# A change to a kernel

A Trainium2 kernel in raw Bass. Each change is traced through the code before it is run; then its result is given, and at the end why.

## The inputs

From the reference program:

~~~python
D_MODEL = 1024
BATCH = 1
SEQ = 256
DEPTH = 2
N_A_LAYERS = DEPTH // 2
N_B_LAYERS = DEPTH - N_A_LAYERS
POOL_WINDOWS = (2, 4, 8, 16)
N_POOL_GROUPS = len(POOL_WINDOWS)
POOL_GROUP = D_MODEL // N_POOL_GROUPS
HEAD_DIM = 128
N_HEADS = D_MODEL // HEAD_DIM
MOBA_BLOCK = 256
MOBA_TOPK = 3
Q_CHUNK = 64
D_FF = ((8 * D_MODEL // 3 + 255) // 256) * 256
ROPE_THETA = 10000.0
EPS = 1e-6
N_SUBLAYERS = 3
N_MOD = 3 * N_SUBLAYERS
MACARON_WEIGHT = 0.5
DEPTH_2 = 1
CHUNK = 64
Q_BLOCK = 128
SSM_WIDTH = 1024
SSM_GROUP = 16
SSM_GROUPS = SSM_WIDTH // SSM_GROUP
SSM_STATE = 64
DT_MIN = 1e-3
DT_MAX = 1e-1
MLA_HEADS = 16
QK_NOPE = 64
QK_ROPE = 32
V_HEAD = 64
Q_LORA = 256
KV_LORA = 256
MLA_WIDTH = MLA_HEADS * V_HEAD
ROPE_BASE = 10000.0
IN_SPLITS = (SSM_WIDTH, SSM_WIDTH, Q_LORA, KV_LORA, QK_ROPE, MLA_WIDTH, D_MODEL, D_MODEL)
IN_WIDTH = sum(IN_SPLITS)
_drawn_inputs = setup_inputs
def setup_inputs(seed=0):
    out = dict(first_inputs(seed))
    for name, value in second_inputs(seed + 1).items():
        if name != "x":
            out[name + "_2"] = value
    return out
def setup_inputs(seed=0):
    import zlib
    import numpy as np
    out = dict(_drawn_inputs(seed))
    spreads = {}
    factors = {'kv_norm': 5.585,
     'k_norm': 8.0,
     'q_norm': 8.0,
     'b_ada_2': 5.838,
     'g_pre_2': 8.0,
     'ssm_log_dt_2': 31.88,
     'ssm_a_re_2': 64.0,
     'ssm_a_im_2': 24.328,
     'ssm_b_re_2': 36.48,
     'ssm_b_im_2': 36.208,
     'ssm_c_re_2': 35.024,
     'ssm_c_im_2': 37.456,
     'b_glu_2': 64.0,
     'g_q_norm_2': 8.0,
     'g_kv_norm_2': 8.0,
     'g_post_2': 64.0}
    for name, (base, spread) in spreads.items():
        noise = np.random.default_rng([zlib.crc32(name.encode()), seed]).standard_normal(out[name].shape)
        drawn = base * np.exp(spread * noise) if base else spread * noise
        out[name] = __import__('jax').numpy.asarray(drawn.astype(out[name].dtype))
    for name, factor in factors.items():
        out[name] = (out[name] * factor).astype(out[name].dtype)
    return out
~~~

## The kernel

This version passes the check below. Parts that the changes do not touch are left out, as marked.

~~~python
from contextlib import ExitStack
import numpy as np
import concourse.bass as bass
from concourse import mybir
F32 = mybir.dt.float32
F32R = mybir.dt.float32r
I32 = mybir.dt.int32
ALU = mybir.AluOpType
ACT = mybir.ActivationFunctionType
AX = mybir.AxisListType.X
P = 128
D = 1024
KT = D // P
T = 256
# ... lines 15 to 20 left out
PHASES = [("ffn0", 66), ("pool", 2), ("ffn1", 66), ("kv", 16), ("ffn2", 66), ("q", 8), ("o", 8), ("ffn3", 66),
          ("lat", 4), ("kr", 1), ("u", 6), ("qup", 4), ("kvup", 4), ("u2", 2), ("zm", 8), ("glm", 8), ("brm", 8),
# ... lines 23 to 37 left out
LATE_ACC = {_b: (_f, _n) for _f, _blocks in enumerate(LATER[:3]) for _n, _b in enumerate(_blocks)}
# ... lines 39 to 41 left out
TILES = [("ffn0", 22, "d"), ("pool", 8, "d"), ("ffn1", 22, "d"), ("k", 8, "a"), ("ffn2", 22, "d"),
         ("ffn3", 22, "d"), ("lat", 4, "a"), ("kr", 1, "a"),
         ("u", 6, "a"), ("qup", 8, "a"), ("kvup", 12, "a"), ("u2", 2, "a"), ("att2+zm", 16, "x"), ("glm", 8, "a"),
# ... lines 45 to 49 left out
TILE_UNITS = {"pool": None, "k": ("kv", 0, 1), "qup": ("qup", 0, 2), "kvup": ("kvup", 0, 3)}
FINISHED, _parts = {}, 0
for _name, _n, _who in TILES:
# ... lines 53 to 55 left out
    for _k in range(_n):
        if _name == "att2+zm":
            if _k % 2 == 0:
                _parts += 1
            FINISHED[TILE[_name] + _k] = ("used", UNIT["zm"] + _k // 2 + 1) if _k % 2 else ("part", _parts)
# ... lines 61 to 69 left out
for _name, _n in [("c", 8), ("c2", 8), ("logdt", 32), ("lr", 32), ("li", 32), ("bias", N_MOD), ("norm_g", 48),
                  ("pool_scale", 8), ("kv_norm", 8), ("k_norm", 1), ("q_norm", 1), ("g_pre", 8), ("ssm_d", 8),
                  ("b_glu", 16), ("g_q", 2), ("g_kv", 2), ("g_post", 8)]:
# ... lines 73 to 82 left out
NCH = T // STEP
# ... lines 84 to 91 left out
def zm_tile(n):
    return TILE["att2+zm"] + 2 * n + 1
def att2_tile(g):
    return TILE["att2+zm"] + 2 * g
# ... lines 96 to 99 left out
def build_program(nc, stream, gstream, vecs_d, cons_d, mask2_d, band_d, xin, pos_d, ssm_bw, ssm_bn, ssm_c, out):
    with ExitStack() as ctx:
# ... lines 102 to 117 left out
        rh = sb("rh", [P, 2 * T])
# ... lines 119 to 128 left out
        arena = sb("arena", [P, 24064])
# ... lines 130 to 156 left out
        ym, zm = region(8, [KT, 2, T])[:, :, 0], region(8, [KT, 2, T])[:, :, 1]
        lat_raw, lat_sq, lat_n = region(8, [4, T]), region(12, [4, T]), region(56, [4, T])
        kr_buf = region(72, [2, T])
        rope2 = rope_tab[0:QK_2, 0:2]
        ang = rope_tab[:, 2:4]
# ... lines 162 to 169 left out
        u2, ba2, toep = region(0, [32, NCH]), region(24, [32, 2, 64]), region(64, [32, 64])
# ... lines 171 to 213 left out
        k_made, k_stored, tt_clear, tt_in = sem("k_made"), sem("k_stored"), sem("tt_clear"), sem("tt_in")
# ... lines 215 to 223 left out
        csilu_done, ang_done, sin_done = sem("csilu_done"), sem("ang_done"), sem("sin_done")
# ... lines 225 to 235 left out
        af_done, ah_done, al_done = sem("af_done"), sem("ah_done"), sem("al_done")
        lsq_done, lsum_done, lrt_done = sem("lsq_done"), sem("lsum_done"), sem("lrt_done")
        krot_done, kr_done, kb_done = sem("krot_done"), sem("kr_done"), sem("kb_done")
# ... lines 239 to 263 left out
        def vec(name, a=0, n=1):
            return vecs[:, VEC[name] + a:VEC[name] + a + n]
# ... lines 266 to 290 left out
        def products(pe, outs, pairs, start=True, stop=True, **kw):
            last = None
            for n, (lh, ll, rh, rl) in enumerate(pairs):
                first, end = start and n == 0, stop and n == len(pairs) - 1
                nc.tensor.matmul(outs, lh, rh, start=first, stop=False, **kw)
                nc.tensor.matmul(outs, lh, rl, start=False, stop=False, **kw)
                last = nc.tensor.matmul(outs, ll, rh, start=False, stop=end, **kw)
# ... lines 298 to 302 left out
        def _(sp):
# ... lines 304 to 307 left out
            def units(name, n):
                for u in range(UNIT[name], UNIT[name] + n):
                    load_unit(sp, u, u % LAND)
# ... lines 311 to 323 left out
            for f in range(4):
# ... lines 325 to 332 left out
                for reps, vector in SEGMENTS[f]:
# ... lines 334 to 337 left out
                            for s in range(3):
                                load_unit(sp, u + 3 * m + s, (u + 3 * m + s) % LAND, i)
                    u += 12 * reps
                    b += 2 * reps if vector else 0
                    if f == 3 and vector == "silu":
                        sp.wait_ge(a_copied, 1)
                        for r in range(2):
                            sp.dma_start(a_dram.rearrange("j (g r n) -> j g r n", g=2, r=2)[:, :, r],
                                         rh[0:32, r * P:(r + 1) * P].rearrange("p (g n) -> p g n", g=2)
                                         ).then_inc(a_stored, 16)
                        sp.wait_ge(masked1, HEADS_1)
                        sp.dma_start(bw.rearrange("p f r n -> p f (r n)"),
                                     ssm_bw.rearrange("f c m -> c f m")).then_inc(bw_in, 16)
                        sp.wait_ge(ah_done, HEADS_1)
                        sp.dma_start(c_raw, ssm_c).then_inc(c_in, 16)
                        sp.wait_ge(a_stored, 16 * 2)
                        powers = a_dram.rearrange("(f j) (g m) -> j g f m", j=4, g=2)
                        for g in range(8):
                            sp.dma_start(a_rep[16 * g:16 * g + 16].rearrange("p f r n -> p f (r n)"),
                                         powers[g // 2, g % 2].unsqueeze(0).to_broadcast(
                                             [16, KT, P])).then_inc(a_in, 16)
                if f == 3:
                    sp.wait_ge(g_done, N_G)
                    sp.dma_start(bn, ssm_bn).then_inc(bn_in, 16)
                load_unit(sp, u, u % LAND)
                if f == 0:
                    g_load(G_POOL)
                    units("pool", 2)
                elif f == 1:
                    units("kv", 16)
                elif f == 2:
                    units("q", 8)
                    units("o", 8)
            sp.wait_ge(masked1, HEADS_1)
            sp.dma_start(con("mask", 2 * T), mask2_d).then_inc(mask_in, 16)
            units("lat", 4)
            units("kr", 1)
            for k in range(STEP - 1):
                sp.wait_ge(w_made, k + 1)
# ... lines 377 to 385 stand in the diff
            for g in range(2):
# ... lines 387 to 395 stand in the diff
                load_unit(sp, u, u % LAND)
            sp.wait_ge(u_stored, 16)
            u_rows = u_dram.rearrange("f (j g p) (t c) -> g t p (f j) c", j=4, g=2, t=STEP)
            for g in range(2):
                for t in range(STEP):
                    r = 64 * g + 16 * t
                    sp.dma_start(u2[r:r + 16], u_rows[g, t]).then_inc(u_in, 16)
            for u in range(UNIT["zm"] + 6, UNIT["glm"] + 4):
                load_unit(sp, u, u % LAND)
            sp.wait_ge(s_done, 8)
            sp.wait_ge(w_stored, 16 * (STEP - 1))
            for t in range(STEP):
                w_rows = (ssm_bw if t == STEP - 1 else w_dram[STEP - 2 - t]).rearrange(
                    "f (j g p) m -> g p (f j) m", j=4, g=2)
                for g in range(2):
                    r = 64 * g + 16 * t
                    sp.dma_start(ba2[r:r + 16].rearrange("p j r n -> p j (r n)"), w_rows[g]).then_inc(ba_in, 16)
            u = UNIT["glm"] + 4
            for k in range(4):
                while u < UNIT["glm"] + Y_AT[k] + 8:
                    load_unit(sp, u, u % LAND)
                    u += 1
                sp.wait_ge(gel_done, 2 * k + 2)
                y_rows = g_dram[2 * k:2 * k + 2].rearrange("f (j g p) (t c) -> g t p (f j) c", j=4, g=2, t=STEP)
                for g in range(2):
                    for t in range(STEP):
                        r = 64 * g + 16 * t
                        sp.dma_start(y_rows[g, t], gel_pairs[r:r + 16, k, 0].rearrange(
                            "p (j c) -> p j c", j=8)).then_inc(gel_stored, 16)
                load_unit(sp, u, u % LAND)
                u += 1
                sp.wait_ge(gel_stored, 128 * (k + 1))
                sp.dma_start(gel_pairs[:, k, 1].rearrange("p (f t) -> p f t", f=2),
                             g_dram[2 * k:2 * k + 2].rearrange("f c t -> c f t")).then_inc(gel_in, 16)
            for u in range(u, N_UNITS):
                load_unit(sp, u, u % LAND)
            for n, (a, b) in enumerate(LAST):
                sp.wait_ge(fin_done, n + 1)
                sp.dma_start(out[:, a:b], x[:, a:b]).then_inc(out_st, 16)
            sp.wait_ge(out_st, 16 * len(LAST))
        @block.tensor
        def _(pe):
# ... lines 438 to 618 left out
            for q in range(2):
                u = UNIT["pool"] + q
                pe.wait_ge(lo_done, u + 1)
                for g in range(2):
                    k0 = 4 * q + 2 * g
                    pe.wait_ge(xl_done, KT * 1 + k0 + 2)
                    for tt in range(2):
                        rows = [(x_hi[:, k0 + k, tt * P:(tt + 1) * P], x_lo[:, k0 + k, tt * P:(tt + 1) * P],
# ... lines 627 to 680 left out
            def q_sum(half):
                pe.wait_ge(q_sqd, 4 * half + 4)
                for h in range(4):
                    for qt in range(2):
                        c = 3 * P + 8 * half + 2 * h + qt
# ... lines 686 to 744 left out
                    scores1(h + 2)
                o_rows(h - 1)
                values1(h)
            o_rows(HEADS_1 - 1)
            sum_squares(5)
            ffn(3, 6)
            sum_squares(6)
            reduce_later(3)
            def lag_step(f):
                if f == 0:
                    pe.wait_ge(bn_in, 16)
                    pe.wait_ge(ca_done, STEP)
                for jj in range(4):
                    for r in range(2):
                        m = nc.tensor.matmul(acc4[32 * jj:32 * jj + 32, 3, 64 * f:64 * f + 64], bn[:, r, 4 * f + jj],
                                             ca[:, r, 4 * f + jj, 0:STEP].rearrange("p a b -> p (a b)"),
                                             start=(r == 0), stop=(r == 1))
                if f == KT - 1:
                    m.then_inc(k_done, 1)
            for f in range(KT):
                lag_step(f)
            first_columns(UNIT["lat"], TILE["lat"], KT * 7)
            for n in range(2, 4):
                column_unit(UNIT["lat"] + n, TILE["lat"] + n, x_hi, x_lo)
            column_unit(UNIT["kr"], TILE["kr"], x_hi, x_lo, n_out=QK_2)
            for n in range(2):
                column_unit(UNIT["u"] + n, TILE["u"] + n, x_hi, x_lo)
            for q in range(2):
                for k in range(2):
                    pe.wait_ge(lsq_done, 2 * q + k + 1)
                    m = nc.tensor.matmul(nrm[:, q * T:(q + 1) * T], ones, lat_sq[:, 2 * q + k], start=(k == 0),
                                         stop=(k == 1))
            m.then_inc(lsum_done, 1)
            wait_freed(pe, TILE["kr"])
            nc.tensor.matmul(acc4[0:QK_2, 2, 0:T], rot2, kr_buf[0:QK_2, 0], start=True,
                             stop=True).then_inc(krot_done, 1)
            for n in range(2, 6):
                column_unit(UNIT["u"] + n, TILE["u"] + n, x_hi, x_lo)
            for n in range(4):
# ... lines 784 to 790 stand in the diff
                    for h in range(2):
                        m = products(pe, tiles[0:QK_2, o % 2, h * T:(h + 1) * T],
                                     [(*w_tile(u, k * 384 + (2 * pair + h) * QK_2, QK_2), a_hi[:, k], a_lo[:, k])
                                      for k in range(2)])
                    m.then_inc(used if pair else part_done, 1)
# ... lines 796 to 801 stand in the diff
                    for h in range(2):
                        m = products(pe, tiles[:, o % 2, h * T:(h + 1) * T],
                                     [(*w_tile(u, k * 512 + (2 * pair + h) * P, P), a_hi[:, 2 + k], a_lo[:, 2 + k])
                                      for k in range(2)])
                    m.then_inc(part_done, 1)
                o = TILE["kvup"] + 3 * n + 2
                wait_bank(pe, o)
                for tt in range(2):
                    m = products(pe, tiles[:, o % 2, tt * T:(tt + 1) * T],
                                 [(a_hi[:, 2 + k, tt * P:(tt + 1) * P], a_lo[:, 2 + k, tt * P:(tt + 1) * P],
                                   *(w[:, u % RING, k * 512:(k + 1) * 512].rearrange("p (h c) -> p h c", c=P)[:, :, V_2:P]
                                     for w in (w_hi, w_lo))) for k in range(2)])
                m.then_inc(used, 1)
                for g in (2 * n, 2 * n + 1):
                    if g == 1:
                        pe.wait_ge(k_copied, 1)
                    wait_freed(pe, TILE["qup"] + g)
                    if g >= 2:
                        pe.wait_ge(qrope_done, g - 1)
                    nc.tensor.matmul(acc4[0:QK_2, 2 + g % 2], rot2, q2[0:QK_2, 2 * g:2 * g + 2], start=True,
                                     stop=True).then_inc(qrot_done, 1)
            def beside(g):
                if g < 0:
                    for n in range(2):
                        column_unit(UNIT["u2"] + n, TILE["u2"] + n, x_hi, x_lo)
                else:
                    column_unit(UNIT["zm"] + g, zm_tile(g), x_hi, x_lo)
            attention(0, 8, att2_tile, q2, k2, v2, QK_2, V_2, ws2, lambda g: (
                pe.wait_ge(qrope_done, g + 1), pe.wait_ge(kb_done, 1), wait_freed(pe, TILE["kvup"] + 11)), beside)
            def state_in(f):
                if f == 0:
                    pe.wait_ge(ba_in, 16 * 2 * STEP)
                    pe.wait_ge(u_in, 16 * 2 * STEP)
                if f >= 4:
                    pe.wait_ge(bu_free, (f - 4) // 2 + 1)
                for jj in range(4):
                    for r in range(2):
                        for g in range(2):
                            rows, c = slice(64 * g, 64 * g + 64), r * T + jj * NCH
                            m = nc.tensor.matmul(acc4[rows, f % 4, c:c + NCH], ba2[rows, 4 * f + jj, r],
                                                 u2[rows, 4 * f + jj], start=True, stop=True)
                m.then_inc(bu_done, 1)
            def state_out(f):
# ... lines 845 to 851 left out
                for jj in range(4):
                    j, jz = 4 * f + jj, 4 * (f % 2) + jj
                    for g in range(2):
                        rows = slice(64 * g, 64 * g + 64)
                        dst = y_out[f % 2][rows, jj * NCH:(jj + 1) * NCH]
                        nc.tensor.matmul(dst, toep[rows, j], u2[rows, j], start=True, stop=False)
# ... lines 858 to 861 left out
            for i, (nm, n) in enumerate(GATES):
                hi, lo = (a_hi, a_lo) if nm == "brm" else (x_hi, x_lo)
                column_unit(UNIT[nm] + n, TILE[nm] + n, hi, lo, al_done if (nm, n) == ("brm", 0) else None, 4)
# ... lines 865 to 870 left out
            for n in range(16):
                column_unit(UNIT["glu"] + n, TILE["glu"] + n, a_hi, a_lo, al_done if n == 0 else None, 12)
# ... lines 873 to 875 left out
            late_columns(UNIT["out"], TILE["out"], a_hi, a_lo, al_done, 20)
# ... lines 877 to 884 left out
        def _(act):
            chain = [0]
            def link(ins):
                chain[0] += 1
                ins.then_inc(act_s, 1)
                act.wait_ge(act_s, chain[0])
# ... lines 891 to 941 left out
            def head_root(n):
# ... lines 943 to 945 left out
                nc.scalar.activation(rh[:], nrm[:], ACT.Sqrt, bias=con("eps", 1),
# ... lines 947 to 971 left out
            nc.scalar.activation(csil[:], vec("c", 0, 8), ACT.Silu).then_inc(csilu_done, 1)
            link(nc.scalar.activation(ssm_s[:, 0], vec("logdt", 0, 32), ACT.Exp))
            act.wait_ge(ang_done, 1)
            link(nc.scalar.activation(ssm_s[:, 1], ssm_s[:, 2], ACT.Exp))
            act.wait_ge(ang_done, 2)
            nc.scalar.activation(ssm_s[:, 5:7], ssm_s[:, 3:5], ACT.Sin).then_inc(sin_done, 1)
            act.wait_ge(one_in, 16)
            squares(0, lambda k: act.wait_ge(x_in, 16))
            for k in range(3):
                split_hi(act, k)
            norm_hi(0)
            ffn(0, 3)
            split("pool", 0, 2)
            split_hi(act, UNIT["ffn1"])
            squares(1, lambda k: act.wait_ge(x_upd, k + 1))
            norm_hi(1)
            split_hi(act, UNIT["ffn1"] + 1)
            act.wait_ge(used, UNIT["pool"] + 1)
            for tt in range(2):
                nc.scalar.copy(pool_z[:, tt, 0:512], acc4[:, 2 * tt]).then_inc(pz_done, 1)
            act.wait_ge(used, UNIT["pool"] + 2)
            for tt in range(2):
                nc.scalar.copy(pool_z[:, tt, 512:D], acc4[:, 2 * tt + 1]).then_inc(pz_done, 1)
            split_hi(act, UNIT["ffn1"] + 2)
            squares(2, lambda k: wait_freed(act, TILE["pool"] + k))
            norm_hi(2)
            ffn(1, 3)
            split("kv", 0, 3)
            squares(3, lambda k: act.wait_ge(x_upd, KT + k + 1), UNIT["kv"] + 3)
            norm_hi(3)
            for h in range(16):
                if h < HEADS_1:
                    evacuate(TILE["k"] + h, tile_of("k", h), kT[:, h])
                head_steps(0, h, TILE["k"], kT)
                split_hi(act, UNIT["kv"] + h + 4)
                if h >= 8:
                    norm_hi_tile(4, h - 8, t_kv, a_hi)
            act.wait_ge(used, UNIT["ffn2"])
# ... lines 1010 to 1015 stand in the diff
            norm_hi(5)
            def q_evacuate(h):
                act.wait_ge(used, UNIT["q"] + h + 1)
                nc.scalar.activation(qT[:, h], qacc[h], ACT.Identity, scale=vec("q_norm")).then_inc(q_out, 1)
                if h == 4:
                    act.wait_ge(q_sums, 1)
                nc.scalar.square(q_sq[:, h % 4], qacc[h]).then_inc(q_sqd, 1)
            def q_root(half):
                act.wait_ge(q_sums, half + 1)
                c = 3 * P + 8 * half
                nc.scalar.activation(q_r[:, 0, 8 * half:8 * half + 8], nrm[:, c:c + 8], ACT.Sqrt, bias=con("eps", 1),
                                     scale=1.0 / HEAD_DIM).then_inc(q_roots, 1)
            def exp_head(h):
                act.wait_ge(shift1, h + 1)
                for qt, cols in ((0, slice(0, P)), (1, slice(P, 3 * P))):
                    nc.scalar.activation(sm1[:, h % 4, cols], sm1[:, h % 4, cols], ACT.Exp,
                                         bias=att1_s[:, 1, h % 2, qt:qt + 1], scale=q_r[:, 1, 2 * h + qt:2 * h + qt + 1],
                                         accum_out=att1_s[:, 2, h % 2, qt:qt + 1]).then_inc(exp1, 1)
            def probs_head(h):
                act.wait_ge(probT1, h + 1)
                if h >= 2:
                    act.wait_ge(av1, h - 1)
                nc.scalar.copy(pt1[:, h % 2], nrm[:, 0:3 * P]).then_inc(probc1, 1)
            def out_hi(h):
                act.wait_ge(av1, h + 1)
                nc.scalar.copy(a_hi[:, h], mods[:, 0:T]).then_inc(ah_done, 1)
            for h in range(HEADS_1):
                if h == 4:
                    q_root(0)
                q_evacuate(h)
                split_hi(act, UNIT["q"] + h + 4)
                if h >= 5 and h < 7:
                    exp_head(h - 5)
            for h in range(HEADS_1):
                if h == 1:
                    q_root(1)
                probs_head(h)
                if h + 2 < HEADS_1:
                    exp_head(h + 2)
                out_hi(h)
                if 1 <= h < 5:
                    split_hi(act, UNIT["o"] + h + 3)
            split("ffn3", 0, 3)
            squares(5, lambda k: act.wait_ge(x_upd, 3 * KT + k + 1), UNIT["ffn3"] + 3)
            norm_hi(6)
            ffn(3, 4)
            split("lat", 0, 3)
            squares(6, lambda k: act.wait_ge(x_upd, 4 * KT + k + 1), UNIT["lat"] + 3)
            norm_hi(7)
            act.wait_ge(k_done, 1)
            nc.scalar.copy(ksb.rearrange("p f m -> p (f m)"), acc4[:, 3]).then_inc(k_copied, 1)
            next_unit = [UNIT["lat"] + 4]
            def ahead(n=1):
                for _ in range(n):
                    if next_unit[0] < N_UNITS:
                        split_hi(act, next_unit[0])
                        next_unit[0] += 1
            for n in range(4):
                evacuate(TILE["lat"] + n, tile_of("lat", n), lat_raw[:, n])
                ahead()
                wait_freed(act, TILE["lat"] + n)
# ... lines 1077 to 1084 stand in the diff
                ahead()
            for n in range(6):
                u_evacuate("u", n, n)
                if n == 1:
# ... lines 1089 to 1096 stand in the diff
                o = TILE["qup"] + g
                evacuate(o, tiles[0:QK_2, o % 2].rearrange("p (h t) -> p h t", h=2), q2[0:QK_2, 2 * g:2 * g + 2])
                if g % 2:
                    ahead()
            act.wait_ge(w_stored, 16 * (STEP - 1))
            act.wait_ge(k_stored, 16)
            for n in range(4):
                for pair in range(2):
                    o = TILE["kvup"] + 3 * n + pair
                    h = 4 * n + 2 * pair
                    evacuate(o, tiles[0:64, o % 2].rearrange("p (h t) -> p h t", h=2), k2[0:64, h:h + 2])
                o = TILE["kvup"] + 3 * n + 2
                evacuate(o, tiles[:, o % 2].rearrange("p (t c) -> p t c", t=2), v2[:, :, 256 * n:256 * (n + 1)])
                ahead()
            exps(0, 0, ws2, QK_2 ** -0.5)
            u_evacuate("u2", 0, 6)
            exps(1, 1, ws2, QK_2 ** -0.5)
            u_evacuate("u2", 1, 7)
            for g in range(8):
                probs_t(g, g, ws2, att2_tile)
                if g:
                    evacuate(zm_tile(g - 1), tiles[:, zm_tile(g - 1) % 2, 0:T], zm[:, g - 1])
                    ahead()
                if g + 2 < 8:
                    exps(g + 2, g + 2, ws2, QK_2 ** -0.5)
            evacuate(zm_tile(7), tiles[:, zm_tile(7) % 2, 0:T], zm[:, 7])
            ahead()
            wait_freed(act, zm_tile(7))
            nc.scalar.activation(zm, zm, ACT.Silu).then_inc(zm_done, 1)
            for n in range(KT):
                act.wait_ge(af_done, 4 + n + 1)
                nc.scalar.copy(a_hi[:, n], t_buf[:, n]).then_inc(ah_done, 1)
            def gelu_tile(f):
                act.wait_ge(y_done, f + 1)
                nc.scalar.activation(gel_p(f), y_out[f % 2][:, 0:T], ACT.Gelu_apprx_tanh).then_inc(gel_done, 1)
            def gelu_hi(f):
                act.wait_ge(gel_in, 16 * (f // 2 + 1))
                nc.scalar.copy(a_hi[:, f].rearrange("p (c t) -> p t c", t=STEP),
                               gel_at(f).rearrange("p (t c) -> p t c", t=STEP)).then_inc(ah_done, 1)
            for i, (nm, n) in enumerate(GATES):
# ... lines 1137 to 1143 left out
                ahead()
# ... lines 1145 to 1151 left out
            for n in range(KT):
                if n >= 2:
                    act.wait_ge(gv_done, n - 1)
                evacuate(TILE["glu"] + 2 * n, tile_of("glu", 2 * n), sig_t[:, n % 2], ACT.Sigmoid,
                         bias=vec("b_glu", 8 + n))
                ahead(2)
# ... lines 1158 to 1163 left out
            for n in range(KT):
                ahead()
                act.wait_ge(af_done, 12 + n + 1)
                nc.scalar.copy(a_hi[:, n], mrg[:, n]).then_inc(ah_done, 1)
            for n in range(KT):
# ... lines 1169 to 1171 left out
                ahead()
# ... lines 1173 to 1175 left out
        def _(dve):
# ... lines 1177 to 1179 left out
            def link(ins):
                chain[0] += 1
                ins.then_inc(dve_s, 1)
                dve.wait_ge(dve_s, chain[0])
            def g_part(b, k, vector, i=0):
                cv = csil[:, k:k + 1] if vector == "silu" else vec("c2", k)
# ... lines 1186 to 1211 left out
            def gate_coef(stage, col, weight):
                dve.wait_ge(g_red, blocks[0])
                link(V.tensor_tensor(coef[:, stage, 24:32], mods[:, col:col + 8], vec("bias", col, 8), ALU.add))
# ... lines 1215 to 1219 left out
            def norm_coef(stage):
                sh, sc, (gname, g0) = STAGE[stage]
                dve.wait_ge(g_red, blocks[0])
                link(V.tensor_tensor(coef[:, stage, 24:32], mods[:, sc:sc + 8], vec("bias", sc, 8), ALU.add))
                link(V.scalar_tensor_tensor(out=coef[:, stage, 0:8], in0=coef[:, stage, 24:32], scalar=1.0,
                                            in1=vec(gname, g0, 8), op0=ALU.add, op1=ALU.mult))
                V.tensor_tensor(coef[:, stage, 8:16], mods[:, sh:sh + 8], vec("bias", sh, 8),
                                ALU.add).then_inc(coef_done, 1)
                dve.wait_ge(coef_done, stage + 1)
            def root(n):
                dve.wait_ge(rt_done, n + 1)
                link(V.reciprocal(rx, rx))
# ... lines 1232 to 1283 left out
            def ffn(f, stage, pre, gate_col, ahead_units, next_stage):
# ... lines 1285 to 1292 left out
                for part, (reps, vector) in enumerate(SEGMENTS[f]):
# ... lines 1294 to 1326 left out
            for b in range(G_PRE):
                g_block(b)
                if b == 1:
                    dve.wait_ge(den_done, 1)
                    V.reciprocal(ssm_s[:, 12], ssm_s[:, 12]).then_inc(den_done, 1)
# ... lines 1332 to 1339 left out
            def split(units):
                for u in units:
# ... lines 1342 to 1348 left out
            gate_coef(1, 40, vec("pool_scale", 0, 8))
# ... lines 1350 to 1361 left out
            def head_norm(n, raw, weight):
# ... lines 1363 to 1365 left out
                link(V.reciprocal(rh[:], rh[:]))
                V.scalar_tensor_tensor(out=rope_kn, in0=raw, scalar=weight,
                                       in1=rh[:].rearrange("p (h t) -> p h t", h=2), op0=ALU.mult,
# ... lines 1369 to 1388 left out
            for h in range(16):
                head_steps(0, h, kT, vec("k_norm"))
# ... lines 1391 to 1411 left out
            def normalise(n, g, ws):
                sm, pt = ws[g % 2]
                dve.wait_ge(ex_done, 4 * (n + 1))
                link(V.reciprocal(att_s[:, g % 2, 12:16], att_s[:, g % 2, 8:12]))
# ... lines 1416 to 1424 left out
            def q_scale(half):
                cols = slice(8 * half, 8 * half + 8)
                dve.wait_ge(q_roots, half + 1)
                link(V.reciprocal(q_r[:, 0, cols], q_r[:, 0, cols]))
# ... lines 1429 to 1440 left out
            def normalise_head(h):
                dve.wait_ge(exp1, 2 * (h + 1))
                link(V.reciprocal(att1_s[:, 3, h % 2, 0:2], att1_s[:, 2, h % 2, 0:2]))
# ... lines 1444 to 1467 left out
                    if h == 2:
                        q_scale(1)
                    max_head(h + 2)
                if h == 0:
                    q_rope(7)
                if h + 2 < HEADS_1:
                    normalise_head(h + 2)
                out_lo(h)
                if 1 <= h < 5:
                    split_lo(dve, UNIT["o"] + h + 3)
            for c in range(2):
                split_lo(dve, UNIT["ffn3"] + c)
            for k in range(KT):
                if k < KT - 2:
                    dve.wait_ge(y_bank, 9 + k // 2 + 1)
                else:
                    dve.wait_ge(used, UNIT["o"] + HEADS_1)
                update(k, yT[k], 5, x_upd)
            split_lo(dve, UNIT["ffn3"] + 2)
            root(5)
            norm_t(6)
            split_lo(dve, UNIT["ffn3"] + 3)
            ffn(3, 6, 4, 152, rng("lat", 0, 3), 7)
            next_unit = [UNIT["lat"] + 4]
            def ahead(n=1):
                for _ in range(n):
                    if next_unit[0] < N_UNITS:
                        split_lo(dve, next_unit[0])
                        next_unit[0] += 1
            def a_part(k, src, ah, signal):
                dve.wait_ge(ah_done, ah)
                V.tensor_tensor(a_lo[:, k], src, a_hi[:, k].bitcast(F32), ALU.subtract).then_inc(signal, 1)
            root(6)
            norm_t(7)
            split_lo(dve, UNIT["lat"] + 3)
            ahead(5)
            dve.wait_ge(g_red, N_G)
            link(V.tensor_tensor(coef[:, 8, 24:32], mods[:, 176:184], vec("bias", 176, 8), ALU.add))
            link(V.tensor_tensor(coef[:, 8, 0:8], coef[:, 8, 24:32], vec("g_post", 0, 8), ALU.mult))
            R = slice(64, 96)
            for n in range(6):
                ahead()
                if n == 1:
                    dve.wait_ge(k_copied, 1)
                    for f in range(KT):
# ... lines 1513 to 1526 stand in the diff
                    V.tensor_tensor(kr_buf[R, 1], kr_buf[R, 0], rope2[R, 0], ALU.mult)
# ... lines 1528 to 1536 stand in the diff
                pair = q2[0:QK_2, 2 * g:2 * g + 2]
                c2, s2 = (rope2[:, n].unsqueeze(1).to_broadcast([QK_2, 2, T]) for n in range(2))
                if g:
                    dve.wait_ge(qrope_done, g)
                dve.wait_ge(qrot_done, g + 1)
                V.tensor_tensor(rope_t[0:QK_2, 0], pair, c2, ALU.mult)
                rotated = acc4[0:QK_2, 2 + g % 2].rearrange("p (h t) -> p h t", h=2)
                link(V.tensor_tensor(rope_t[0:QK_2, 1], rotated, s2, ALU.mult))
                V.tensor_tensor(pair, rope_t[0:QK_2, 0], rope_t[0:QK_2, 1], ALU.add).then_inc(qrope_done, 1)
            for n in range(4):
                ahead()
                q2_rope(2 * n)
                q2_rope(2 * n + 1)
            def att2_out(g):
                wait_tile(dve, att2_tile(g))
                V.tensor_copy(ym[:, g], tiles[:, att2_tile(g) % 2, 0:T]).then_inc(freed["d"], 1)
            dve.wait_ge(mask_in, 16)
            dve.wait_ge(w_stored, 16 * (STEP - 1))
            scores_max(0, 0, ws2)
            scores_max(1, 1, ws2)
            ahead()
            normalise(0, 0, ws2)
            ahead()
            for g in range(8):
                if g + 1 < 8:
                    normalise(g + 1, g + 1, ws2)
                if g + 2 < 8:
                    scores_max(g + 2, g + 2, ws2)
                att2_out(g)
                if g:
                    ahead()
            wait_freed(dve, att2_tile(7))
            dve.wait_ge(zm_done, 1)
            for n in range(KT):
                V.tensor_tensor(t_buf[:, n], ym[:, n], zm[:, n], ALU.mult).then_inc(af_done, 1)
            dve.wait_ge(af_done, 4 + KT)
            def ssm_part(n):
                k, part = divmod(n, 4)
                (cs, sn), v, (m0, m1), z = rot_t[k % 2], ssm_v, (ssm_m[:, 0], ssm_m[:, 1]), ssm_z[k % 2]
                if part == 0:
                    if k:
                        dve.wait_ge(zz_done, k)
                    else:
                        dve.wait_ge(al_done, 4 + KT)
# ... lines 1581 to 1606 left out
            def gel_lo(f):
                dve.wait_ge(ah_done, 20 + f + 1)
                V.tensor_tensor(a_lo[:, f].rearrange("p (c t) -> p t c", t=STEP),
                                gel_at(f).rearrange("p (t c) -> p t c", t=STEP),
                                a_hi[:, f].rearrange("p (c t) -> p t c", t=STEP).bitcast(F32),
                                ALU.subtract).then_inc(al_done, 1)
            ahead()
            for n in range(KT):
                a_part(n, t_buf[:, n], 13 + n, al_done)
            for i, (nm, n) in enumerate(GATES):
                ahead()
# ... lines 1618 to 1628 left out
            for n in range(KT):
                wait_tile(dve, TILE["glu"] + 2 * n + 1)
                wait_freed(dve, TILE["glu"] + 2 * n)
                V.scalar_tensor_tensor(out=gel_at(n), in0=tiles[:, (TILE["glu"] + 2 * n + 1) % 2, 0:T],
                                       scalar=vec("b_glu", n), in1=sig_t[:, n % 2], op0=ALU.add,
# ... lines 1634 to 1636 left out
                ahead(2)
# ... lines 1638 to 1643 left out
            for n in range(KT):
# ... lines 1645 to 1648 left out
                V.tensor_tensor(mrg[:, n], mrg[:, n], gel_at(n), ALU.add).then_inc(af_done, 1)
                ahead()
                if n:
                    a_part(n - 1, mrg[:, n - 1], 28 + n, al_done)
            a_part(7, mrg[:, 7], 36, al_done)
            ahead(KT)
# ... lines 1655 to 1660 left out
            for n, (a, b) in enumerate(LAST):
# ... lines 1662 to 1666 left out
        def _(pool):
            chain = [0]
            G = nc.gpsimd
            def link(ins):
                chain[0] += 1
                ins.then_inc(pool_s, 1)
                pool.wait_ge(pool_s, chain[0])
# ... lines 1674 to 1698 left out
            lr, li = vec("lr", 0, 32), vec("li", 0, 32)
            pool.wait_ge(vec_in, 16)
            pool.wait_ge(act_s, 1)
            G.tensor_tensor(S(2), lr, S(0), ALU.mult).then_inc(ang_done, 1)
            link(G.tensor_tensor(S(7), li, S(0), ALU.mult))
            reduce_angle(S(7), S(4), S(3), S(8), S(9), S(15))
            G.tensor_copy(S(19), S(8)).then_inc(ang_done, 1)
            pool.wait_ge(act_s, 2)
            pool.wait_ge(sin_done, 1)
# ... lines 1708 to 1729 left out
                power = [p[:, 0], p[:, 1]]
                cmul([q[:, 0], q[:, 1]], power, power, tmp[:, 0:4].rearrange("p a b -> p (a b)"))
                p, step = q, step + 1
            for table, n in ((base_t, CH), (chunk_t, NCH // CH)):
                link(G.memset(table[:, 0, :, 0:1], 1.0))
                link(G.memset(table[:, 1, :, 0:1], 0.0))
                w = 1
                while w < n:
                    cmul([table[:, c, :, w:2 * w] for c in range(2)], [table[:, c, :, 0:w] for c in range(2)],
                         [p[:, c].unsqueeze(2).to_broadcast([P, 32, w]) for c in range(2)], tmp[:, :, 0:w])
                    q = spare[step % 2]
                    power = [p[:, 0], p[:, 1]]
                    cmul([q[:, 0], q[:, 1]], power, power, tmp[:, 0:4].rearrange("p a b -> p (a b)"))
                    p, w, step = q, 2 * w, step + 1
            G.memset(tmp[:, :, 0:1], 0.0).then_inc(base_done, 1)
            pool.wait_ge(base_done, 1)
            R = slice(64, 96)
            pool.wait_ge(pos_in, 16)
            pool.wait_ge(con_in, 16)
            link(G.tensor_copy(tmp_a[R], pos_i[R].bitcast(I32)))
            link(G.tensor_scalar(theta[R], tmp_a[R], con("invf", 1)[R], None, ALU.mult))
            reduce_angle(theta[R], ang[R, 1], ang[R, 0], tmp_a[R], tmp_b[R], pos_i[R])
            link(G.memset(rope2[0:64, 0], 1.0))
            link(G.memset(rope2[0:64, 1], 0.0))
            G.tensor_copy(tmp_b[R], tmp_a[R]).then_inc(ang_done, 1)
            pool.wait_ge(ang_done, 3)
            for n in range(4):
                pool.wait_ge(kn_done, n + 1)
                if n:
                    pool.wait_ge(rope_done, n)
                G.tensor_tensor(rope_t[:, 0], rope_kn, cos1.unsqueeze(1).to_broadcast([P, 2, T]),
                                ALU.mult).then_inc(hcos_done, 1)
            for h in range(HEADS_1):
                pool.wait_ge(q_out, h + 1)
                if h >= 2:
                    pool.wait_ge(q_roped, h - 1)
                G.tensor_tensor(q_cos[:, h % 2], qT[:, h], cos1, ALU.mult).then_inc(q_cosd, 1)
            pool.wait_ge(hcos_done, 4)
            pool.wait_ge(q_cosd, HEADS_1)
# ... lines 1769 to 1774 stand in the diff
                j = slice(8 * k, 8 * k + 8)
                a = [base_t[:, c, j].unsqueeze(2).to_broadcast([P, 8, NCH // CH, CH]) for c in range(2)]
                b = [chunk_t[:, c, j].unsqueeze(3).to_broadcast([P, 8, NCH // CH, CH]) for c in range(2)]
                o = [t.rearrange("p (j a b) -> p j a b", j=8, b=CH) for t in rot_t[k % 2]]
                cmul(o, a, b, rh[:].rearrange("p (j a b) -> p j a b", j=8, b=CH), tab_done)
            pool.wait_ge(kb_done, 1)
            pool.wait_ge(qrope_done, 8)
            table_step(0)
            pool.wait_ge(tab_done, 1)
            pool.wait_ge(sm_done, 8)
            table_step(1)
            pool.wait_ge(tab_done, 2)
            pool.wait_ge(af_done, 4 + KT)
            for z in ssm_z:
                link(G.memset(z[:, :, :, 0:1], 0.0))
            for k in range(4):
                (cs, sn), z = rot_t[k % 2], ssm_z[k % 2]
                rows = lambda t: t.rearrange("p (j c) -> p j c", c=NCH)[:, :, 0:NCH - 1]
                pool.wait_ge(vs_done, k + 1)
                if k >= 2:
                    pool.wait_ge(y_done, 2 * k - 2)
                link(G.tensor_tensor(z[:, 0, :, 1:], rows(ssm_v[:, 0]), rows(cs), ALU.mult))
                G.tensor_tensor(z[:, 1, :, 1:], rows(ssm_v[:, 0]), rows(sn), ALU.mult).then_inc(zp_done, 1)
                pool.wait_ge(zp_done, k + 1)
                if k + 2 < 4:
                    pool.wait_ge(zz_done, k + 1)
                    table_step(k + 2)
                    pool.wait_ge(tab_done, k + 3)
def columns(w):
    k, n = w.shape
    return w.reshape(k // P, P, n // P, P).transpose(2, 1, 0, 3).reshape(n // P, P, -1)
def padded(a):
    return np.pad(a, ((0, 0), (0, 0), (0, WIDTH - a.shape[2])))
def ffn_units(w_in, w_out):
    gate_up, rows = columns(w_in), w_out.reshape(FFN_TILES, P, D)
    out = np.empty((66, P, WIDTH), w_in.dtype)
    for j in range(FFN_TILES):
        out[g_unit(0, j)] = gate_up[j]
# ... lines 1813 to 1817 left out
def constants():
# ... lines 1819 to 1822 left out
    for name, first, half in (("rot1", 0, 64), ("rot2", 64, 16)):
        m = np.zeros((P, P if name == "rot1" else QK_2), np.float32)
        for i in range(half):
            m[first + half + i, first + i] = -1.0
            m[first + i, first + half + i] = 1.0
# ... lines 1828 to 1830 left out
    ang = (inv[:, None] * pos[None, :]).astype(np.float32)
    put("cos1", np.tile(np.cos(ang), (2, 1)).astype(np.float32))
    put("sin1", np.tile(np.sin(ang), (2, 1)).astype(np.float32))
# ... lines 1834 to 1840 left out
    for g, w in enumerate(POOL_W):
        mean = (1.0 / np.minimum(t + 1, w)).astype(np.float32)
        for part, (first, cols) in enumerate(((0, slice(0, BAND)), (P, slice(P, T)))):
# ... lines 1844 to 1851 left out
def kernel(**inp):
# ... lines 1853 to 1893 left out
    for c, part in enumerate(("re", "im")):
# ... lines 1895 to 1917 left out
~~~

## The check

Each version is built for the chip and then run in the instruction-level simulator with its race detector on. The run must end, and the outputs must be finite and agree with the reference within bounds. A version can fail by a data race, a semaphore race, a deadlock, NaN or inf, wrong values, a read of memory that it has not written, or a refusal by the build. The simulator fills memory that was never written with NaN and refuses most reads of bytes that still belong to an earlier tile.

## Change 1, to the kernel above

~~~diff
--- before.py
+++ after.py
@@ -377,9 +377,12 @@
                 sp.dma_start(w_dram[k].rearrange("f c m -> c f m"),
                              wt[:, k].rearrange("p f r n -> p f (r n)")).then_inc(w_stored, 16)
             units("u", 6)
+            units("qup", 4)
             sp.wait_ge(k_made, 1)
             sp.dma_start(k_dram.rearrange("f c m -> c f m"), ksb).then_inc(k_stored, 16)
-            units("qup", 4)
+            units("kvup", 4)
+            units("u2", 2)
+            units("zm", 4)
             sp.wait_ge(k_stored, 16)
             sp.wait_ge(tt_clear, 1)
             k_rows = k_dram.rearrange("f (j g p) m -> g p (f j) m", j=4, g=2)
@@ -387,9 +390,6 @@
                 for t in range(STEP):
                     r = 64 * g + 16 * t
                     sp.dma_start(toep[r:r + 16, :, 16 * t:], k_rows[g][:, :, 0:64 - 16 * t]).then_inc(tt_in, 16)
-            units("kvup", 4)
-            units("u2", 2)
-            units("zm", 4)
             wait_freed(sp, TILE["u2"] + 1)
             sp.dma_start(u_dram.rearrange("f c t -> c f t"), uT).then_inc(u_stored, 16)
             for u in range(UNIT["zm"] + 4, UNIT["zm"] + 6):
@@ -784,7 +784,7 @@
                 u = UNIT["qup"] + n
                 pe.wait_ge(lo_done, u + 1)
                 if n == 0:
-                    pe.wait_ge(al_done, 4)
+                    pe.wait_ge(al_done, 2)
                 for pair in range(2):
                     o = TILE["qup"] + 2 * n + pair
                     wait_bank(pe, o)
@@ -796,6 +796,8 @@
             for n in range(4):
                 u = UNIT["kvup"] + n
                 pe.wait_ge(lo_done, u + 1)
+                if n == 0:
+                    pe.wait_ge(al_done, 4)
                 for pair in range(2):
                     o = TILE["kvup"] + 3 * n + pair
                     wait_bank(pe, o)
@@ -1010,6 +1012,8 @@
             nc.scalar.copy(v1[:, 0], acc4[:, 0:2].rearrange("p a b -> p (a b)")).then_inc(v_done, 1)
             act.wait_ge(a_turned, 1)
             nc.scalar.copy(rh[0:32, 0:2 * P], nrm[0:32, 0:2 * P]).then_inc(a_copied, 1)
+            act.wait_ge(ang_done, 3)
+            nc.scalar.activation(rope2[64:96], ang[64:96, 0:2], ACT.Sin).then_inc(sin_done, 1)
             ffn(2, 4)
             split("q", 0, 3)
             squares(4, lambda k: act.wait_ge(x_upd, 2 * KT + k + 1), UNIT["q"] + 3)
@@ -1077,8 +1081,6 @@
                 nc.scalar.square(lat_sq[:, n], lat_raw[:, n]).then_inc(lsq_done, 1)
             evacuate(TILE["kr"], tile_of("kr", 0)[0:QK_2], kr_buf[0:QK_2, 0])
             ahead()
-            act.wait_ge(ang_done, 3)
-            nc.scalar.activation(rope2[64:96], ang[64:96, 0:2], ACT.Sin).then_inc(sin_done, 1)
             def u_evacuate(name, n, f):
                 evacuate(TILE[name] + n, tile_of(name, n).rearrange("p (c t) -> p t c", t=STEP),
                          uT[:, f].rearrange("p (t c) -> p t c", t=STEP))
@@ -1089,8 +1091,8 @@
                     act.wait_ge(lsum_done, 1)
                     nc.scalar.activation(rh[:], nrm[:], ACT.Sqrt, bias=con("eps", 1),
                                          scale=1.0 / 256).then_inc(lrt_done, 1)
-                if n == 3:
-                    for k in range(4):
+                if n in (2, 3):
+                    for k in (2 * n - 4, 2 * n - 3):
                         act.wait_ge(af_done, k + 1)
                         nc.scalar.copy(a_hi[:, k], lat_n[:, k]).then_inc(ah_done, 1)
             for g in range(8):
@@ -1513,14 +1515,16 @@
                         m = V.scalar_tensor_tensor(out=ksb[:, f, 0:16], in0=con("eye16", 16), scalar=vec("ssm_d", f),
                                                    in1=ksb[:, f, 0:16], op0=ALU.mult, op1=ALU.add)
                     m.then_inc(k_made, 1)
-                if n == 2:
                     dve.wait_ge(lrt_done, 1)
-                    link(V.reciprocal(rh[:], rh[:]))
-                    for k in range(4):
-                        V.scalar_tensor_tensor(out=lat_n[:, k], in0=lat_raw[:, k],
-                                               scalar=vec("g_q", k) if k < 2 else vec("g_kv", k - 2),
-                                               in1=rh[:, (k // 2) * T:(k // 2 + 1) * T], op0=ALU.mult,
-                                               op1=ALU.mult).then_inc(af_done, 1)
+                    for q, (name, k0) in enumerate((("g_q", 0), ("g_kv", 2))):
+                        half = rh[:, q * T:(q + 1) * T]
+                        link(V.reciprocal(half, half))
+                        for k in range(2):
+                            V.scalar_tensor_tensor(out=lat_n[:, k0 + k], in0=lat_raw[:, k0 + k], scalar=vec(name, k),
+                                                   in1=half, op0=ALU.mult, op1=ALU.mult).then_inc(af_done, 1)
+                if n in (2, 3):
+                    for k in (2 * n - 4, 2 * n - 3):
+                        a_part(k, lat_n[:, k], 8 + k + 1, al_done)
                 if n == 4:
                     dve.wait_ge(krot_done, 1)
                     dve.wait_ge(sin_done, 2)
@@ -1528,9 +1532,6 @@
                     link(V.tensor_tensor(rope_t[R, 0, 0], acc4[R, 2, 0:T], rope2[R, 1], ALU.mult))
                     V.tensor_tensor(kr_buf[R, 1], kr_buf[R, 1], rope_t[R, 0, 0], ALU.add).then_inc(kr_done, 1)
                     dve.wait_ge(kr_done, 1)
-                    dve.wait_ge(af_done, 4)
-                    for k in range(4):
-                        a_part(k, lat_n[:, k], 8 + k + 1, al_done)
             for n in range(4):
                 ahead()
             def q2_rope(g):
@@ -1769,6 +1770,7 @@
             pool.wait_ge(w_made, STEP - 1)
             G.memset(toep, 0.0).then_inc(tt_clear, 1)
             pool.wait_ge(tt_clear, 1)
+            pool.wait_ge(al_done, 4)
             pool.wait_ge(kr_done, 1)
             G.tensor_copy(k2[64:96], kr_buf[64:96, 1].unsqueeze(1).to_broadcast([32, HEADS_2, T])).then_inc(kb_done, 1)
             def table_step(k):
~~~

### Trace

**Step 1, the diff in order.**
- SP: `units("qup", 4)` moves ahead of the `k_made` wait and the `ksb` store. `kvup`, `u2` and the first four `zm` units move ahead of the `toep` DMAs. Touches landing slots, `k_made`, `k_stored`, `tt_clear`, `tt_in`.
- PE: `qup` waits `al_done` 2 instead of 4. `kvup` gains `al_done` 4.
- ACT: the Sin into `rope2[64:96]` moves from after `kr` to before `ffn(2, 4)` (`ang_done` 3, `sin_done`).
- ACT: `a_hi` copies 0..3 move from n=3 to pairs at n=2 and n=3.
- DVE: the reciprocal of `rh` and the `lat_n` products move from n=2 to n=1, in halves. The `a_part` calls move from n=4 to n=2 and n=3, and `dve.wait_ge(af_done, 4)` goes.
- Pool: adds `al_done` 4 before the `k2[64:96]` copy.

**Step 2, numbering of units.** Count from `UNIT["lat"]`: kr=4, u=5..10, qup=11..14, kvup=15..18, u2=19,20, zm=21 on. DVE runs `ahead(5)` (4..8), then n=0..5 splits 9..14. ACT splits 4..7 in the lat loop, 8 after kr, then 9..14 in the six `u_evacuate` calls, 15..18 in the qup loop and 19..22 in the kvup loop.

**Step 3, can DVE at n=1 block for ever on `lrt_done`?** At that point DVE has split units up to 10. `lrt_done` comes from ACT at n=1 after `lsum_done`. PE signals that after u0 and u1 (units 5 and 6, already split) and four `lsq_done`, which ACT gives in the lat loop. No link of this chain needs DVE beyond unit 10. `k_made` is attached before this wait. The chain runs.

**Step 4, the ACT and DVE ping-pong.** At n=2 ACT evacuates u2, splits 11, waits `af_done` 1 and 2 (given by DVE at n=1), and raises `ah_done` from 8 to 9 and 10. DVE at n=2 splits 11, and `a_part(0)` waits 8+0+1=9, `a_part(1)` waits 10. At n=3, k=2*3-4=2 and 3: ACT waits `af_done` 3 and 4 and gives 11 and 12; DVE waits 11 and 12. Then `al_done` is 4. Later counts (`af_done` 4+n+1, `a_part` with 13+n, `al_done` 4+KT) keep their bases. The counts agree.

**Step 5, same-engine hazards on DVE.** Is `lat_n[:, k]` complete when `a_part` reads it, now that `af_done` 4 is not awaited? `ah_done` 9+k follows ACT's `act.wait_ge(af_done, k + 1)`, which follows the DVE write, so the order passes through ACT. `link(V.reciprocal(half, half))` is awaited before its two products, for columns 0:256 and 256:512. `vec("g_kv", k)` with k=0,1 gives the columns `k - 2` gave. All operands are SBUF fp32, and the scalar is [P,1]. Legal.

**Step 6, the earlier write of `lat_n`.** `region(56, [4, T])` is now written one trip sooner. Both versions wait on `lrt_done`. What did the old n=2 trip add? The split of unit 11, whose load SP issued after issuing the `ksb` store, not after its completion. Likely that gave no completion order over the store. The SP `w_made` waits precede the u loads, which DVE has consumed up to unit 10 by n=1, and `k_copied` is awaited at n=1. No protection by a completed access was lost.

**Step 7, PE operands.** qup reads `a_hi[:, k], a_lo[:, k]` for k=0,1, so `al_done` 2 suffices: the increments are by DVE in order of k. kvup reads 2+k, and waits 4 before its first product. Each `al_done` follows the `a_hi` copy through `ah_done`. Covered.

**Step 8, PSUM bank 2.** `krot` writes `acc4[0:QK_2, 2, 0:T]`, read by DVE at n=4. The first q rotation writes `acc4[0:QK_2, 2]`. Formerly `al_done` 4 came after that read; now it comes at n=3, before it. Does anything else hold the rotation back? It sits after kvup n=0, which has `pe.wait_ge(lo_done, u + 1)` for unit 15. DVE splits 15 only in the loop after n=5, behind the linked read of `acc4` and the `kr_done` wait. The bank conflict is excluded by `lo_done`.

**Step 9, `q2` written sooner.** qup tiles can now be evacuated into `q2` while DVE is still in n=3 or n=4, reading `lat_n` (56..59) and `kr_buf` (72..73). Before, `al_done` 4 also covered both. The placement of `q2` is left out. Indirect evidence: `toep` holds 64..71, cleared by Pool independently of q2; `ym` and `zm` hold 8..23 and `u2` 0..7 during attention; `ba2` (24..39) is loaded only after `s_done` 8, which fits scores operands there. A 16-unit `q2` fits 24..39 or 40..55. No printed line makes it overlap; a residual risk stays.

**Step 10, Pool's `k2` copy.** It waited `kr_done`, which DVE formerly gave after the `lat_n` products and before `a_part`. It now needs `al_done` 4 and `kr_done`, both given by DVE without waiting for Pool's copy. `tt_clear` is signalled before both. It is only stricter, with no cycle.

**Step 11, SP order.** Loading qup needs landing slots from units at or before 13, which ACT and DVE free without `k_stored`. The `ksb` store follows, so ACT's `k_stored` wait before kvup evacuation is met: splits 15..18 precede it and need loads that follow the store's issue. kvup, u2 and zm 0..3 then need splits up to unit 23 at most; 19..22 come in ACT's kvup loop, 23 in its first `u2` evacuation, and that point was already required before the `u_stored` DMA in the old order. The `toep` DMAs still wait `k_stored` 16 and `tt_clear`; `u2` rows load afterwards. The first consumer is `state_out`, after attention and `state_in`; its waits (845 to 851) are left out and unaltered. Nothing in attention, as printed, waits `tt_in`.

**Step 12, the early Sin.** `ang_done` 3 is given by Pool before its four `hcos_done` steps, which the k heads need, so ACT cannot hang here. `ang` and `rope2[0:64]` were already written that early and kept until use. Could rows 64:96 of `rope2` serve as scratch in between? Pool's angle scratch ends by `ang_done` 3; no printed later write names `rope_tab`. Its declaration is left out. `sin_done` is 1 by then, becomes 2, and DVE waits for 2. The Sin operands are SBUF on the same partitions; the Trainium skill (ScalarE: Activation LUTs) says a switch of table set costs time, and that the back end places the load.

**Step 13, weighing.** Counts, cycles and the shared bank close. The riskiest new accesses are the rotation into `acc4` bank 2, closed by `lo_done` of unit 15, and the earlier `q2` writes, where placement is unseen but indirect evidence favours no overlap. The forecast is a pass, with a race through an unseen alias as the main alternative.

Verdict before the run: it passes the check (chance of passing: 85 in 100).

### Result

The version failed with a data race.

~~~text
RaceCondition: Single-core race (core 0)
WRITE(arena) without proper synchronization with prior op READ(arena) that updates k_stored to 16, but this WRITE only waited on k_stored >= 0. The prior op is SDMA packets on HWDGE queue of SP (qSPDynamicHW) engines 0,1,2,3,4,5,6,7,8,9,10,11,12,13,14,15 (#382 on engine 0).
Prior Instruction I-1015 :  SP DMACopy wait:S[k_made]>=1 out=[dt.float32@k_dram_set:[[64, 128], [8192, 8], [1, 64]]] in=[dt.float32@arena_set+9728:[[24064, 128], [64, 8], [1, 64]]] queue=qSPDynamicHW mode=Copy oob_is_err=True cce_op=AluOpType.bypass single_packet=False ant_dge_precooked=True  update:S[k_stored]+=16
Current Instruction I-16880 :  PL TensorCopy wait:S[kr_done]>=1 out=[dt.float32@arena_set+1546240:[[24064, 32], [1, 4096]]] in=[dt.float32@arena_set+1558784:[[24064, 32], [0, 16], [1, 256]]]  update:S[kb_done]++1
~~~

## Trying a fix

Pool's `k2[64:96]` copy overwrites `ksb` while the SP store `k_dram` may still read it. Offset 1546240 is row 64 times 24064 plus 6144, so `k2` spans columns 6144 to 10239; `ksb` spans 9728 to 10239. Formerly `qup` loads followed the store on the same rings. `kr_done` follows DVE's split of unit 13, a `qup` unit, and a later packet's write comes after an earlier packet's read. The change moves `units("qup", 4)` ahead of the store, so `kr_done` no longer implies that read is over; `al_done` 4 does not either. Pool needs the store's completion, `k_stored` 16. ACT already waits for it before its `k2[0:64]` writes, and DVE's later splits use units loaded after the store. Waiting on Pool keeps the new load order.

~~~diff
--- before.py
+++ after.py
@@ -1772,4 +1772,5 @@
             pool.wait_ge(tt_clear, 1)
             pool.wait_ge(al_done, 4)
+            pool.wait_ge(k_stored, 16)
             pool.wait_ge(kr_done, 1)
             G.tensor_copy(k2[64:96], kr_buf[64:96, 1].unsqueeze(1).to_broadcast([32, HEADS_2, T])).then_inc(kb_done, 1)
~~~

The copy then follows all 16 increments of the only printed DMA that raises `k_stored`. No cycle arises: the store needs `k_made` and the `qup` loads, whose landing slots ACT and DVE free without `kb_done`, and Pool signals `tt_clear` before the new wait. No count changes. The remaining risk is a second race hidden by the first, likely at the earlier `q2` writes or the early Sin, whose placements are left out. Chance of passing: 86 in 100.

The patched version passed the check.

The patched version passed, which confirms the missing wait and shows no second fault; it was not run on a chip. The patch cures the fault and keeps every part of the change; Pool's copy gives up overlap with the rest of the store. One clause is false: "DVE's later splits use units loaded after the store". At n=5 DVE splits unit 14, a `qup` unit loaded before it; that holds from unit 15. The risk named at `q2` and the Sin was a guess at left-out placements.

## Why change 1 failed

The Trainium skill (DMA: Bandwidth & Descriptors) says that when a later descriptor on one engine's queue completes, the earlier ones have finished reading. The `qup` loads behind the store protected its source that way. The body of `load_unit` is left out; that its DMAs run on the store's rings is inferred from the pass of the version before the change. Now the first load behind it is `kvup`, unit 15, which DVE splits only after `kr_done`. A chip has no other order here either, so `k_dram` could receive `kr_buf` values (not run).

The trace in hindsight. Step 6 goes wrong. That the later load's place "gave no completion order over the store" does not hold, and neither does "No protection by a completed access was lost". It looked for the store's completion only; the store's source needs a finished read, and a later load's write on the same ring gives that. It also asked only about `lat_n`.

Step 10 tested the Pool copy for cycles and called it "only stricter", without asking what bytes `k2` covers or whether the store was done. The printed ACT lines showed the need: `act.wait_ge(k_stored, 16)` stands before the evacuations into `k2[0:64, h:h + 2]`, while Pool's write to `k2[64:96]` had no such wait. Step 11 saw the store move behind `qup` but did not check the later writes to its source bytes.

Step 9 spent its suspicion on `q2` and offered 24..39 as a place for it; the message's address puts `k2` there. The patched version passed with the earlier `q2` writes in it. Step 13 is wrong in turn: it names the bank 2 rotation and the `q2` writes as the riskiest accesses and leaves out Pool's write to `k2[64:96]`.

To carry over. When loads move from behind a DMA store to before it on the same queue, list every later write to the store's source bytes and check whether only those loads' completion proved the read finished; a wait on the store's semaphore by one writer of a buffer is a hint that its other writers need one.
